# A change to a kernel

A Trainium2 kernel in raw Bass. Each change is traced through the code before it is run; then its result is given, and at the end why.

## The inputs

From the reference program:

~~~python
D_MODEL = 2048
BATCH = 1
SEQ = 256
DEPTH = 1
N_META = 16
CONV_W = D_MODEL // 2
N_CONV_GROUPS = 16
CONV_K = 3
RWKV_W = D_MODEL // 2
HEAD_N = 64
N_RWKV_HEADS = RWKV_W // HEAD_N
DECAY_LORA = 96
AAA_LORA = 96
GATE_LORA = 256
D_FF = 5632
FFN_K = 3
RMS_EPS = 1e-6
GN_EPS = 64e-5
DECAY_SCALE = math.exp(-0.5)
CONV_COLS = 3 * CONV_W
RWKV_COLS = 3 * RWKV_W + DECAY_LORA + AAA_LORA + GATE_LORA
IN_COLS = CONV_COLS + RWKV_COLS
N_MIXERS = 4
HEAD_DIM = 64
N_HEADS = D_MODEL // HEAD_DIM
N_KV_HEADS = N_HEADS // 4
GQA_GROUP = N_HEADS // N_KV_HEADS
WINDOW = 128
Q_BLOCK = 128
DIFF_HEADS = D_MODEL // (2 * HEAD_DIM)
DIFF_V_DIM = 2 * HEAD_DIM
HGRN_HEAD_DIM = 128
HGRN_HEADS = D_MODEL // HGRN_HEAD_DIM
HGRN_CHUNK = 64
IDX_HEADS = 16
IDX_DIM = 64
TOPK_MAX = 256
CONV_WIDTH = 3
NUM_BUCKETS = 32
MAX_DISTANCE = 128
N_SWA = len(range(0, DEPTH, N_MIXERS))
N_DIFF = len(range(1, DEPTH, N_MIXERS))
N_HGRN = len(range(2, DEPTH, N_MIXERS))
SWA_IN = sum(SWA_SPLITS)
def setup_inputs(seed=0):
    out = dict(first_inputs(seed))
    for name, value in second_inputs(seed + 1).items():
        if name != "x":
            out[name + "_2"] = value
    return out
def setup_inputs(seed=0):
    import zlib
    import numpy as np
    out = dict(_drawn_inputs(seed))
    spreads = {}
    factors = {'w_decay_up': 8.0, 'k_k': 7.489, 'ln_x_b': 3.223, 'swa_sinks_2': 5.346}
    for name, (base, spread) in spreads.items():
        noise = np.random.default_rng([zlib.crc32(name.encode()), seed]).standard_normal(out[name].shape)
        drawn = base * np.exp(spread * noise) if base else spread * noise
        out[name] = __import__('jax').numpy.asarray(drawn.astype(out[name].dtype))
    for name, factor in factors.items():
        out[name] = (out[name] * factor).astype(out[name].dtype)
    return out
~~~

## The kernel

This version passes the check below. Parts that the changes do not touch are left out, as marked.

~~~python
import math
from contextlib import ExitStack
import numpy as np
import concourse.bass as bass
from concourse import mybir
F32 = mybir.dt.float32
F32R = mybir.dt.float32r
ALU = mybir.AluOpType
ACT = mybir.ActivationFunctionType
P = 128
D = 2048
KT = D // P
SEQ = 256
N_META = 16
L = SEQ + N_META
D_FF = 5632
# ... lines 17 to 27 left out
LG = SEQ + 2
TG = L - LG
TU = L - SEQ
PROJECTIONS = [("w_in", 13, 8), ("w_out", 4, 8), ("gate_up", 22, 8), ("down", 4, 22),
               ("in2", 6, 8), ("out2", 4, 8), ("up2", 22, 8), ("down2", 4, 22)]
FIRST, GROUPS, CHUNKS = {}, {}, {}
_n = 0
for _name, _g, _c in PROJECTIONS:
    FIRST[_name], GROUPS[_name], CHUNKS[_name] = _n, _g, _c
# ... lines 37 to 49 left out
C = 64
# ... lines 51 to 94 left out
    def add(self):
        self.n = self.n + 1
        return self.n
    def enter(self, i, first, per_turn):
        self.start, self.per_turn = self.n, per_turn
# ... lines 100 to 102 left out
def program(nc, d):
    with ExitStack() as ctx:
# ... lines 105 to 118 left out
        wh = persistent("wh", [P, RING, 2, 512], F32R)
        wl = persistent("wl", [P, RING, 2, 512], F32R)
        vec = persistent("vec", [P, N_VEC])
        ident = persistent("ident", [P, P])
        ones = persistent("ones", [P, P])
        bones = persistent("bones", [P, P])
        rstd = persistent("rstd", [P, L])
        rstd_post = persistent("rstd_post", [P, L])
        LENT = base[0] - 4 * L
        sq = persistent("sq", [P, 2, L])
        sq_sum = persistent("sq_sum", [P, L])
        sq_last = persistent("sq_last", [P, 4, L])
# ... lines 131 to 134 left out
        sums = persistent("sums", [P, 2, 2])
        partial, spread = sums[:, 0], sums[:, 1]
        warmed = gn_eps
        R = base[0]
# ... lines 139 to 146 stand in the diff
        ych = region("ych", [P, RT, LG], 82816, F32R)
        ycl = region("ycl", [P, RT, LG], 91072, F32R)
        cum = region("cum", [P, RT, L], 99328)
        pe1 = region("pe1", [P, RT, C + 1], 108032)
# ... lines 151 to 196 left out
        gt = region("gt", [P, 4, LG], 52224)
        cv = region("cv", [P, 4, SEQ], 56352)
        sg = region("sg", [P, 4, SEQ], 60448)
        ut = region("ut", [P, 4, SEQ], 64544)
# ... lines 201 to 227 left out
        ps = ctx.enter_context(nc.psum_tensor("ps", [P, 8, 512], F32))
# ... lines 229 to 237 left out
        x_high, x_low, h_ready = sem("x_high"), sem("x_low"), sem("h_ready")
        sq_ready, sq_added = sem("sq_ready"), sem("sq_added")
        last_sq, gained, eps_ready = sem("last_sq"), sem("gained"), sem("eps_ready")
# ... lines 241 to 243 left out
        group_read = sem("group_read")
        cv_ready, sg_ready, av_ready, act_high, act_low = (sem("cv_ready"), sem("sg_ready"), sem("av_ready"),
                                                           sem("act_high"), sem("act_low"))
        dve_step, z_edge_zero = sem("dve_step"), sem("z_edge_zero")
# ... lines 248 to 274 left out
        ups_ready = sem("ups_ready")
# ... lines 276 to 281 left out
        G0, n = {}, 0
        for name, groups, _ in PROJECTIONS:
            G0[name] = n
# ... lines 285 to 288 left out
        def over(ap, tiles):
            return ap.unsqueeze(1).broadcast_to([ap.shape[0], tiles, ap.shape[1]])
        SUMS = [("w_in", L), ("w_out", LG), ("gate_up", LG), ("down", SEQ),
                ("in2", SEQ), ("out2", SEQ), ("up2", SEQ)]
        SUM = {name: s for s, (name, _) in enumerate(SUMS)}
        TOKENS = dict(SUMS)
# ... lines 295 to 301 stand in the diff
            if name in OUTPUTS:
                return [(0, 0, 0, n)]
            first = min(n, 512 - n)
            return [(0, n, 0, first)] + ([(1, n, first, n - first)] if first < n else [])
        def x_halves(name):
            if name == "up2":
                return x2[:, :, 0], x2[:, :, 1]
            if name == "gate_up":
                return xh[:, :, TG:L], xl[:, :, TG:L]
            return xh, xl
        def token_parts(name):
            parts = -(-TOKENS[name] // P)
            m = TOKENS[name] // parts
            return [(b, m * b, m) for b in range(parts)]
        root_column, inverse_column = root[:, 0:3], root[:, 4:7]
        XSPLIT = {"w_in": 0, "gate_up": 1, "in2": 2, "up2": 3}
        PAIRS = D_FF // 512
# ... lines 319 to 344 left out
        def _(sp):
# ... lines 346 to 352 left out
            for name, groups, chunks in PROJECTIONS:
                weights = d[name]
                first = FIRST[name]
                if first == 0:
# ... lines 357 to 368 left out
                    for n in range(RING, 4 * RING):
# ... lines 370 to 374 left out
                        for dst, src, sem_of in later[0:2]:
                            sp.dma_start(dst[:], d[src]).then_inc(sem_of, 16)
                        later = later[2:]
                        if n == 3 * RING - 1:
                            sp.dma_start(vec[:, KT:N_VEC], d["vec"][:, KT:N_VEC]).then_inc(vec_rest, 16)
# ... lines 380 to 389 left out
        def _(pool):
# ... lines 391 to 395 left out
            pool.memset(sq_last[:, 0, 0:P], 1.0).then_inc(spare_ready, 1)
            pool.wait_ge(eps_ready, 2)
            for s, (name, n) in enumerate(SUMS):
                q0 = SQ0[name]
                def add(k, slot):
                    pool.wait_ge(sq_ready, q0 + k + 1)
                    pool.wait_ge(sq_added, q0 + k)
                    pool.tensor_tensor(sq_sum[:, 0:n], sq_sum[:, 0:n], sq[:, slot, 0:n], ALU.add).then_inc(sq_added, 1)
# ... lines 404 to 414 stand in the diff
                    pool.wait_ge(nsinks_ready, 1)
                    for i in range(N_PAIRS):
                        first = 8 * (i // 4) + i % 4
                        if i >= 2:
# ... lines 419 to 421 left out
                if s:
                    continue
# ... lines 424 to 439 left out
        def _(act):
            def high(n, slot):
                if not isinstance(n, int):
                    act.wait_ge(landed[slot], (n - slot) * (16 // RING) + 16)
                    act.wait_ge(chunk_used, n - (RING - 1))
                else:
                    act.wait_ge(landed[slot], 16 * (n // RING + 1))
                    if n >= RING:
                        act.wait_ge(chunk_used, n - RING + 1)
                act.activation(wh[:, slot], raw[:, slot], ACT.Copy).then_inc(high_ready, 1)
            def highs(first, count, slot=0):
                if isinstance(first, int):
                    count = clamp(first, count)
                for c in range(count):
                    high(first + c, (slot + c) % RING)
            def clamp(first, count):
                return max(0, min(count, N_CHUNKS - first))
            def square(src, index, n):
                if index >= 2:
                    act.wait_ge(sq_added, index - 1)
                act.activation(sq[:, index % 2, 0:n], src, ACT.Square).then_inc(sq_ready, 1)
            def take_root(name):
                act.wait_ge(ss_done, SUM[name] + 1)
                if name in OUTPUTS:
# ... lines 464 to 468 left out
                    act.wait_ge(row_again, OUTPUTS.index(name) + 1)
# ... lines 470 to 474 left out
            def x_tile(name, k, t0, gain):
                n = TOKENS[name]
                act.activation(x_halves(name)[0][:, k, 0:n], h[:, k, t0:t0 + n], ACT.Copy, scale=vcol(gain, k)).then_inc(x_high, 1)
                if FIRST[name]:
                    square(h[:, k, t0:t0 + n], SQ0[name] + k, n)
            def opening(name, tile):
                first = FIRST[name]
                for c in range(8):
                    tile(2 * c)
                    if c == 0 and first == 0:
                        act.wait_ge(half_landed, 16)
                        act.activation(wh[:, 0, 0], raw[:, 0, 0], ACT.Copy).then_inc(half_high, 1)
# ... lines 487 to 491 left out
                    if c == 0:
                        act.wait_ge(landed[0], 16)
                        act.activation(wh[:, 0, 1], raw[:, 0, 1], ACT.Copy).then_inc(high_ready, 1)
# ... lines 495 to 497 left out
                    else:
                        highs(4 + c - 3, 1, (c - 3) % RING)
                if first:
                    highs(first + 16, 1)
                    take_root(name)
                    highs(first + 17, 2, 1)
                else:
                    for k in range(KT):
                        square(h[:, k], k, L)
                        if k in (3, 7, 11):
                            highs(9 + k // 4, 1, (9 + k // 4) % RING)
                    highs(12, 4)
                    take_root(name)
            def mix_group(name, g, src, n):
                if g == 3:
                    x = OUTPUTS.index(name)
                    for k in range(4):
                        if k < 3:
# ... lines 516 to 525 stand in the diff
                    act.wait_ge(chunk_used, FIRST[name] + (g + 1) * CHUNKS[name])
                    act.activation(second[:], ps[:, b:b + 4, SEQ:2 * SEQ], ACT.Copy).then_inc(second_ready, 1)
                act.wait_ge(group_read, G0[name] + g + 1)
                for k in range(4 * g, 4 * g + 4):
                    square(src[:, k, :], SQ0[name] + k, n)
                act.wait_ge(sq_ready, SQ0[name] + 4 * g + 4)
                for k in range(4 * g, 4 * g + 4):
                    act.activation(src[:, k, :], src[:, k, :], ACT.Copy, scale=vcol(POST_GAIN[name], k)).then_inc(gained, 1)
            def kept(name):
                return min(FIRST[name] + 4 * CHUNKS[name] + RING - 1, N_CHUNKS)
            def plain(name, evacuate, skipped=0, stops={}, ahead=0, late=0):
                first, per = FIRST[name], CHUNKS[name]
# ... lines 538 to 559 left out
            def more(first, count):
                slot = first % RING
# ... lines 562 to 565 left out
            act.dma_start(vec[:, 0:KT], d["vec"][:, 0:KT]).then_inc(vec_landed, 16)
# ... lines 567 to 603 left out
            act.activation(rkr[:], kn[:], ACT.Square).then_inc(pre_act, 1)
# ... lines 605 to 696 left out
            def residual_tile(name, k, t0, gain, base):
                act.wait_ge(h_ready, base + k + 1)
                x_tile(name, k, t0, gain)
            def feed_forward(name, block2):
# ... lines 701 to 710 left out
                def low_halves(p, half):
                    act.wait_ge(chunk_used, p * 16 + (first + 8 + 8 * half))
                    act.wait_ge(group_read, p * 2 + (G0[name] + half - 1))
                    act.wait_ge(rstd_ready, SUM[name] + 1)
                    act.activation(ups[half][:], ps[:, 4 * half:4 * half + 4, SEQ:2 * SEQ], ACT.Copy).then_inc(ups_ready, 1)
                def pair(p):
                    if block2:
                        highs(p * 16 + (first + 12), 1)
                        low_halves(p, 0)
                        highs(p * 16 + (first + 13), 2, 1)
                        gated(p)
                        highs(p * 16 + (first + 15), 6, 3)
                        low_halves(p, 1)
                        highs(p * 16 + (first + 21), 3, 1)
# ... lines 725 to 731 stand in the diff
                gated(0)
                highs(first + 20, 4)
                activated(0)
                highs(first + 24, 4)
                with act.Fori(1, PAIRS) as p:
# ... lines 737 to 741 left out
            opening("in2", lambda k: residual_tile("in2", k, TU, "norm0", 16))
            act.dma_start(sinks[:], d["sinks"]).then_inc(sinks_landed, 16)
            act.wait_ge(bias_stored, 16)
            act.wait_ge(x_high, 48)
            bias_src = bass.AP(scratch.tensor, 0, [[1, P], [384, N_HEADS], [1, SEQ]])
            act.dma_start(bias[:], bias_src).then_inc(bias_landed, 16)
            highs(FIRST["in2"] + 19, 6, 3)
# ... lines 749 to 790 left out
            opening("up2", lambda k: residual_tile("up2", k, TU, "norm2", 32))
            feed_forward("up2", True)
            act.wait_ge(chunk_used, FIRST["down2"])
# ... lines 794 to 797 left out
            def square_rows(g, t):
                if g + t:
                    act.wait_ge(squared, 2 * g + t)
                act.activation(spent[:], ps[:, 2 * g + t, :], ACT.Square, accum_out=squares[:, t, g:g + 1]).then_inc(squared, 1)
            def squares_of_rows(g):
                if g < 3:
                    act.wait_ge(chunk_used, FIRST["down2"] + (g + 1) * CHUNKS["down2"])
# ... lines 805 to 824 left out
        def _(dve):
            steps = Count()
            def half_split(kk):
                dve.tensor_tensor(wl[:, 0, kk], raw[:, 0, kk], wh[:, 0, kk].bitcast(F32), ALU.subtract).then_inc((half_low, low_ready)[kk], 1)
            def low(n, slot):
                dve.wait_ge(high_ready, n + 1)
                dve.tensor_tensor(wl[:, slot], raw[:, slot], wh[:, slot].bitcast(F32), ALU.subtract).then_inc(low_ready, 1)
            def lows(first, count, slot=0):
                for c in range(count):
                    low(first + c, (slot + c) % RING)
            def clamp(first, count):
                return max(0, min(count, N_CHUNKS - first))
            def more(first, count):
                slot = first % RING
# ... lines 839 to 841 left out
            def inverse_root(name, dst):
                s, n = SUM[name], TOKENS[name]
                dve.wait_ge(root_ready, s + 1)
                dve.reciprocal(dst[:, 0:n], root[:, 0:n]).then_inc(rstd_ready, 1)
                dve.wait_ge(rstd_ready, s + 1)
            def inverse_column_of(name):
                dve.wait_ge(root_ready, SUM[name] + 1)
                b, _, m = token_parts(name)[-1]
                dve.reciprocal(inverse_column[0:m, 0:b + 1], root_column[0:m, 0:b + 1]).then_inc(column_ready, 1)
                dve.wait_ge(row_done, OUTPUTS.index(name) + 1)
            def x_low_tile(name, k, t0, gain):
                n = TOKENS[name]
                dve.wait_ge(x_high, 16 * XSPLIT[name] + k + 1)
# ... lines 855 to 905 left out
            def group_full(name, g):
                ahead = {("w_out", 0): 4, ("in2", 0): 6}.get((name, g), 0)
                dve.wait_ge(chunk_used, FIRST[name] + (g + 1) * CHUNKS[name] + ahead)
# ... lines 909 to 920 left out
            def z_read(g):
# ... lines 922 to 925 left out
                if g == 6:
                    dve.tensor_tensor(z[:, 24:26, 1:L + 1], ps[:, 0:2, 0:L], over(rstd[:, 0:L], 2), ALU.mult).then_inc(front_read, 1)
                    dve.tensor_tensor(z[:, 26:28, 1:L + 1], ps[:, 2:4, 0:L], over(rstd[:, 0:L], 2), ALU.mult).then_inc(group_read, 1)
# ... lines 929 to 931 left out
            def z_shift(g):
# ... lines 933 to 935 left out
                dve.tensor_tensor(zd[:], z[:, 4 * g:4 * g + 4, 0:L], z[:, 4 * g:4 * g + 4, 1:L + 1],
                                  ALU.subtract).then_inc(dve_step, 1)
                dve.wait_ge(dve_step, steps.add())
# ... lines 939 to 947 left out
            def keys_by_rate():
# ... lines 949 to 953 left out
                last.then_inc(dve_step, 1)
                dve.wait_ge(dve_step, steps.add())
# ... lines 956 to 964 left out
            def inverse_lengths(c, half):
# ... lines 966 to 968 left out
                dve.tensor_scalar(part, part, 1e-12, None, ALU.max).then_inc(dve_step, 1)
                dve.wait_ge(dve_step, steps.add())
                dve.reciprocal(part, part).then_inc(dve_step, 1)
                steps.add()
            def unit_keys(c):
                n, t0 = CHUNK_LENGTHS[c], T0[c]
                dve.wait_ge(dve_step, steps.n)
                dve.scalar_tensor_tensor(kn[:, :, t0:t0 + n], kn[:, :, t0:t0 + n], -1.0, rkr[:, :, t0:t0 + n], ALU.mult,
                                         ALU.mult).then_inc(dve_step, 1)
                dve.wait_ge(dve_step, steps.add())
                dve.scalar_tensor_tensor(b_[:, :, t0:t0 + n], kn[:, :, t0:t0 + n], -1.0, b_[:, :, t0:t0 + n], ALU.mult,
                                         ALU.mult).then_inc(keys_ready, 1)
            def factors(c):
                n, t0 = CHUNK_LENGTHS[c], T0[c]
                dst = fac[c % 2]
# ... lines 984 to 1038 left out
            def conv_read(s):
# ... lines 1040 to 1044 left out
                if part == 2:
# ... lines 1046 to 1048 left out
                    dve.tensor_tensor(bg[:, 0:2], ps[:, 0:2, 2:LG + 2], over(rstd[:, TG:L], 2), ALU.mult).then_inc(front_read, 1)
                    dve.tensor_tensor(bg[:, 2:4], ps[:, 2:4, 2:LG + 2], over(rstd[:, TG:L], 2), ALU.mult).then_inc(group_read, 1)
                else:
                    if half:
                        dve.wait_ge(taps_done, half)
                    dst = hg if part else cg
                    dve.tensor_tensor(dst[:, 0:2], ps[:, 0:2, 0:LG + 2], over(rstd[:, TG - 2:L], 2), ALU.mult).then_inc(front_read, 1)
                    dve.tensor_tensor(dst[:, 2:4], ps[:, 2:4, 0:LG + 2], over(rstd[:, TG - 2:L], 2), ALU.mult).then_inc(group_read, 1)
# ... lines 1057 to 1061 left out
            def conv_rest(s):
                for age in range(4):
# ... lines 1064 to 1067 left out
                    if part == 1 and age == 0:
                        dve.wait_ge(group_read, g + 1)
                        dve.tensor_tensor(cg[:], cg[:], hg[:], ALU.mult).then_inc(dve_step, 1)
                        conv_step[0] = steps.add()
                    elif part == 1 and age == 1:
                        dve.wait_ge(dve_step, conv_step[0])
                        for j in range(4):
                            last = dve.tensor_scalar(cc[:, j], cg[:, j, 0:LG], vcol("conv_w", 4 * half + j), None, ALU.mult)
                        last.then_inc(dve_step, 1)
                        conv_step[0] = steps.add()
                    elif part == 1:
                        tap = age - 1
                        dve.wait_ge(dve_step, conv_step[0])
# ... lines 1081 to 1086 left out
                        else:
                            last.then_inc(dve_step, 1)
# ... lines 1089 to 1103 left out
            def level_matrix(c, l):
                if l == 2:
                    dve.wait_ge(tt_ready, level(c, 0))
                dve.tensor_tensor(am[l % 2][:], ga[:], over(lmask[:, l], RT), ALU.mult).then_inc(am_ready, 1)
            def bonus_keys(c):
# ... lines 1109 to 1111 left out
                dve.tensor_tensor(zr, zr, r_k, ALU.mult).then_inc(dve_step, 1)
                dve.wait_ge(dve_step, steps.add())
# ... lines 1114 to 1118 left out
            def inverse_spread(c, half):
                part = ysq[c][:, TILE_HALF[half], 0:CHUNK_LENGTHS[c]]
                dve.wait_ge(yroot_ready, c + 1)
                dve.reciprocal(part, part).then_inc(dve_step, 1)
                steps.add()
            def unit_y(c):
                n, t0 = CHUNK_LENGTHS[c], T0[c]
                dve.wait_ge(dve_step, steps.n)
                dve.tensor_tensor(kn[:, :, t0:t0 + n], kn[:, :, t0:t0 + n], ysq[c][:, :, 0:n], ALU.mult).then_inc(yn_ready, 1)
            def gated_bonus(t0, t1, landed_bonuses):
# ... lines 1129 to 1133 left out
                last.then_inc(dve_step, 1)
                steps.add()
            def gated(t0, t1, units):
                out = yg[:, :, t0 - TG:t1 - TG]
                dve.wait_ge(yn_ready, units)
                dve.tensor_tensor(out, kn[:, :, t0:t1], gatew[:, :, t0 - TG:t1 - TG], ALU.mult).then_inc(dve_step, 1)
                dve.wait_ge(dve_step, steps.add())
                dve.tensor_tensor(out, out, z[:, 20:28, 1 + t0:1 + t1], ALU.add).then_inc(yg_ready, 1)
            for c in range(N_RC):
# ... lines 1143 to 1148 left out
                dve.tensor_tensor(grk[:], grams(6)[:, :, 1], over(gmask[:, 1], RT), ALU.mult).then_inc(k_masked, 1)
                dve.wait_ge(gram_done, 2 * c + 2)
                dve.tensor_tensor(am[0][:], grams(4)[:, :, 0], over(lmask[:, 0], RT), ALU.mult).then_inc(am_ready, 1)
                dve.tensor_copy(ga[:], grams(4)[:, :, 0]).then_inc(dve_step, 1)
                ga_step = steps.add()
                dve.tensor_tensor(grb[:], grams(4)[:, :, 1], over(gmask[:, 1], RT), ALU.mult).then_inc(b_masked, 1)
                if c == 0:
                    z_shift(6)
                dve.wait_ge(dve_step, ga_step)
# ... lines 1158 to 1164 left out
                dve.tensor_tensor(tn[:], bank(7), over(identc[:], RT), ALU.add).then_inc(tn_ready, 1)
                dve.tensor_tensor(tt[:], bank(6), over(identc[:], RT), ALU.add).then_inc(tt_ready, 1)
# ... lines 1167 to 1218 left out
                if c < LAST:
                    dve.wait_ge(s_done, c + 1)
                    ends = pend[:, c].rearrange("p (b f) -> p b f", b=2).unsqueeze(3).broadcast_to([P, 2, 4, C])
                    if c:
                        dve.wait_ge(st_ready, c)
                        dve.tensor_tensor(by_half(st[:]), by_half(st[:]), halves(4), ALU.add).then_inc(dve_step, 1)
                        dve.wait_ge(dve_step, steps.add())
# ... lines 1226 to 1245 left out
            dve.tensor_tensor(yrl[:, :, TA - TG:LG], yg[:, :, TA - TG:LG], yrh[:, :, TA - TG:LG].bitcast(F32),
                              ALU.subtract).then_inc(y_low, 1)
            refill(s + 1)
            def mix_out(name, dst, n):
# ... lines 1250 to 1259 stand in the diff
                        return
                    group_full(name, g)
                    if name in WIDE:
                        dve.wait_ge(second_ready, 3 * WIDE.index(name) + g + 1)
                        dve.tensor_tensor(dst[:, 4 * g:4 * g + 4, :], banks(g, 0, n), second[:], ALU.add).then_inc(group_read, 1)
                        return
                    dve.tensor_copy(dst[:, 4 * g:4 * g + 4, :], banks(g, 0, n)).then_inc(group_read, 1)
# ... lines 1267 to 1269 left out
            dve.wait_ge(group_read, G0["gate_up"])
            dve.wait_ge(h_again, 16)
            def residual(src, n, t0, k, count, row=None):
                tiles, row = src[:, k:k + count, 0:n], over(rstd_post[:, 0:n] if row is None else row, count)
                dve.tensor_tensor(tiles, tiles, row, ALU.mult).then_inc(dve_step, 1)
                dve.wait_ge(dve_step, steps.add())
                dst = h[:, k:k + count, t0:t0 + n]
                dve.tensor_tensor(dst, dst, tiles, ALU.add).then_inc(h_ready, count)
            def residual_pairs(name, src, n, t0, gain):
                base = 16 * (XSPLIT[name] - 1)
                def pair(c):
                    if c == 0:
                        dve.wait_ge(gained, 3 * base // 4 + 12)
                        residual(src, n, t0, 0, 1, ps[:, 3, 0:n])
                        residual(src, n, t0, 1, 1, ps[:, 3, 0:n])
                        dve.wait_ge(rstd_ready, 2 * XSPLIT[name])
# ... lines 1286 to 1295 stand in the diff
                for j in range(4):
                    dve.tensor_scalar(dst[:, j], gt[:, j, 0:SEQ], vcol(taps, tile0 + j), None, ALU.mult).then_inc(dve_step, 1)
                    t[j] = steps.add()
                between(0)
                for tap in (1, 2):
                    if tap == 2:
                        between(1)
                    for j in range(4):
                        dve.wait_ge(dve_step, t[j])
                        ins = dve.scalar_tensor_tensor(dst[:, j], gt[:, j, tap:tap + SEQ],
                                                       vcol(taps, tile0 + (stride * tap + j)), dst[:, j],
                                                       ALU.mult, ALU.add)
                        if done is not None and tap == 2 and j == 3:
                            ins.then_inc(done, 1)
                        else:
                            ins.then_inc(dve_step, 1)
                            t[j] = steps.add()
            def feed_forward(name, block2):
# ... lines 1314 to 1325 stand in the diff
                    def between(x):
                        if opened and x:
                            lows(first + 18, 2, 2)
                            return
                        lows(p * 16 + (first + (17 if opened else 13) + x), 1, 1 + x)
                    dve.wait_ge(chunk_used, p * 16 + (first + (14 if opened else 8)))
                    if not (isinstance(p, int) and p + P0 == 0):
# ... lines 1333 to 1339 stand in the diff
                    convolve(cv, p * 4, "conv_ffn2" if block2 else "conv_ffn", 2 * FT if block2 else FT, between,
                             cv_ready)
                def upped(p):
                    def between(x):
                        lows(p * 16 + (first + 21 + x), 1, 1 + x)
                    dve.wait_ge(chunk_used, p * 16 + (first + 16))
                    if block2:
                        if isinstance(p, int) and p == 0:
                            dve.tensor_tensor(gt[:, :, 2:2 + SEQ], ps[:, 4:8, 0:SEQ], over(rstd[:, 0:SEQ], 4),
# ... lines 1349 to 1360 stand in the diff
                    dve.tensor_tensor(av[:], sg[:], ut[:], ALU.mult).then_inc(av_ready, 1)
                def split(p):
                    dve.wait_ge(av_ready, p + P0 + 1)
# ... lines 1364 to 1370 stand in the diff
                    lows(p * 16 + (first + 15), 6, 3)
                    upped(p)
                    lows(p * 16 + (first + 23), 1, 3)
                    split(p)
# ... lines 1375 to 1381 left out
                with dve.Fori(1, PAIRS) as p:
                    steps.enter(p, 1, per_turn)
                    pair(p)
                    steps.leave(PAIRS - 1)
# ... lines 1386 to 1389 left out
            dve.wait_ge(group_read, G0["in2"])
# ... lines 1391 to 1436 left out
            for i in range(N_PAIRS + 2):
# ... lines 1438 to 1441 left out
                if i < N_PAIRS:
# ... lines 1443 to 1445 left out
                    if i % 4 == 0:
                        dve.wait_ge(group_read, G0["in2"] + 3 + i // 4)
# ... lines 1448 to 1461 left out
            dve.wait_ge(group_read, G0["up2"])
# ... lines 1463 to 1469 left out
            def gained_rows(g):
                if g < 3:
# ... lines 1472 to 1476 left out
                    if g == 2:
                        dve.wait_ge(squared, 6)
                        dve.tensor_reduce(partial[:], squares[:, :, 0:3], mybir.AxisListType.X, ALU.add).then_inc(dve_step, 1)
                        dve.wait_ge(dve_step, steps.add())
# ... lines 1481 to 1495 left out
        def _(pe):
# ... lines 1497 to 1500 left out
            def last_group(name, moving, n):
                per = CHUNKS[name]
                n0 = FIRST[name] + 3 * per
                pe.wait_ge(group_read, G0[name] + 2)
                for c in range(per):
                    pe.wait_ge(low_ready, n0 + c + 1)
                    slot = (n0 + c) % RING
# ... lines 1508 to 1510 left out
                    for kk, m in order:
                        k = 2 * c + kk
                        hi, lo = moving(k)
                        out = ps[:, 4 + m, 0:n]
                        w_high, w_low = wh[:, slot, kk, m * P:(m + 1) * P], wl[:, slot, kk, m * P:(m + 1) * P]
                        pe.matmul(out, w_high, hi, start=(k == 0), stop=False)
                        pe.matmul(out, w_high, lo, start=False, stop=False)
                        last = pe.matmul(out, w_low, hi, start=False, stop=(k == 2 * per - 1))
# ... lines 1519 to 1521 left out
            def chunks_of(name, n0, slot0, parity, moving, n, rows, before=None, whole=True):
                per = CHUNKS[name]
                for c in rows:
                    if whole:
                        pe.wait_ge(low_ready, n0 + (c - rows[0] + 1))
# ... lines 1527 to 1540 stand in the diff
                            pe.matmul(out, w_high, hi, start=(k == 0), stop=False)
                            pe.matmul(out, w_high, lo, start=False, stop=False)
                            last = pe.matmul(out, w_low, hi, start=False, stop=(k == 2 * per - 1))
                    last.then_inc(chunk_used, 1)
            def spare(b, count):
                for _ in range(count):
                    pe.matmul(ps[:, b, 3 * P:4 * P], ones[:], ones[:], start=True, stop=True)
            def square_sum(name):
                output = name in OUTPUTS
                if output:
# ... lines 1551 to 1563 stand in the diff
                        last = pe.matmul(ps[:, b, col:col + n], ones[:], sq_sum[:, t:t + n], start=True, stop=True)
                last.then_inc(ss_done, 1)
                if output:
                    spare(3, 3)
                    pe.wait_ge(column_ready, OUTPUTS.index(name) + 1)
                    for row_bank, done in ((3, row_done), (2, row_again)):
                        for b, t, m in token_parts(name):
# ... lines 1571 to 1574 left out
            def whole(name, moving, halves, n, before):
                for parity in range(2):
                    pe.wait_ge(group_read, G0[name] + parity - 1)
                    group(name, parity, parity, moving, n, None if parity else before)
                pe.wait_ge(group_read, G0[name] + 1)
# ... lines 1580 to 1591 left out
            def tile_ready(name):
                return lambda k: pe.wait_ge(x_low, 16 * XSPLIT[name] + k + 1)
# ... lines 1594 to 1665 left out
            def fill(s):
                for x in FILL[s]:
# ... lines 1668 to 1681 left out
                    for m in range(4):
# ... lines 1683 to 1685 left out
                        w_high, w_low = wh[:, n % RING, kk, m * P:(m + 1) * P], wl[:, n % RING, kk, m * P:(m + 1) * P]
# ... lines 1687 to 1944 left out
            chunks_of("w_out", FIRST["w_out"] + 4, 0, 1, y_of, LG, range(0, 4))
            pe.wait_ge(y_low, 4)
            chunks_of("w_out", FIRST["w_out"] + 8, 0, 0, y_of, LG, range(4, 8))
            chunks_of("w_out", FIRST["w_out"] + 12, 0, 1, y_of, LG, range(4, 8))
            pe.wait_ge(group_read, G0["w_out"] + 1)
# ... lines 1950 to 1952 left out
            def feed_forward(name):
                n = TOKENS[name]
                r0 = G0[name]
                high, low = x_halves(name)
                def x_gate(k):
                    return high[:, k, 0:n], low[:, k, 0:n]
                def x_up(k):
                    return high[:, k, n - SEQ:n], low[:, k, n - SEQ:n]
# ... lines 1961 to 1967 stand in the diff
                    pe.wait_ge(group_read, 2 * p + r0)
                    group(name, 2 * p + 1, 1, second, SEQ)
            def down(name, p0):
                whole(name, lambda k: (act2[:, k], None), lambda k: (act2[:, k, 0], act2[:, k, 1]), SEQ,
# ... lines 1972 to 1975 left out
            def in2_piece(g, c0, c1):
                n0 = FIRST["in2"] + 8 * g + c0
                chunks_of("in2", n0, n0 % RING, 0, x_of(SEQ), SEQ, range(c0, c1))
            pe.wait_ge(group_read, G0["in2"] + 1)
            in2_piece(2, 0, 8)
            pe.wait_ge(group_read, G0["in2"] + 2)
# ... lines 1982 to 1985 left out
            def fill_attention(part):
                for x in part:
# ... lines 1988 to 1990 left out
                    if x < 48:
                        g, k = 3 + x // 16, x % 16
                        if k == 0:
                            pe.wait_ge(group_read, G0["in2"] + g)
                        hi, lo = xh[:, k, 0:SEQ], xl[:, k, 0:SEQ]
                    else:
                        k = x - 48
                        if k == 0:
                            pe.wait_ge(group_read, G0["out2"])
                        pe.wait_ge(o_low, k + 1)
                    for m in range(4):
                        w_high, w_low = wh[:, n % RING, kk, m * P:(m + 1) * P], wl[:, n % RING, kk, m * P:(m + 1) * P]
# ... lines 2003 to 2011 left out
            def scores(i):
# ... lines 2013 to 2015 left out
                if i % 4 == 1:
                    pe.wait_ge(group_read, G0["in2"] + 3 + g2)
# ... lines 2018 to 2063 left out
            pe.wait_ge(group_read, G0["out2"] + 1)
# ... lines 2065 to 2068 left out
            def turn_h(t):
                pe.wait_ge(group_read, G0["down2"])
                pe.wait_ge(h_ready, 48)
# ... lines 2072 to 2078 left out
            for g in range(4):
                if g < 2:
                    pe.wait_ge(group_read, G0["down2"] - 1)
# ... lines 2082 to 2087 left out
                for c, kk, t in order:
                    n = FIRST["down2"] + g * per + c
                    slot = n % RING
# ... lines 2091 to 2095 left out
                    if g == 0 and t == 0:
                        pe.wait_ge(act_low, PAIRS + k // 4 + 1)
# ... lines 2098 to 2119 left out
def _constants():
    i = np.arange(P)
    same_head = (i[:, None] // C == i[None, :] // C).astype(np.float32)
    src, dst = i[:, None] % C, i[None, :] % C
# ... lines 2124 to 2142 left out
def kernel(**inputs):
# ... lines 2144 to 2151 left out
    for half in range(2):
# ... lines 2153 to 2156 left out
    up2 = a["ffn_w_up_2"][0].reshape(D, 2, -1, 512).transpose(0, 2, 1, 3).reshape(D, -1)
# ... lines 2158 to 2188 left out
~~~

## The check

Each version is built for the chip and then run in the instruction-level simulator with its race detector on. The run must end, and the outputs must be finite and agree with the reference within bounds. A version can fail by a data race, a semaphore race, a deadlock, NaN or inf, wrong values, a read of memory that it has not written, or a refusal by the build. The simulator fills memory that was never written with NaN and refuses most reads of bytes that still belong to an earlier tile. The race detector takes semaphore waits and drains, with what follows from them, as order. Queue order serves between TensorE's matmuls and transposes, except in the row-tile case below; on another engine it does not order a compute instruction's write after an earlier compute instruction's read, whatever the distance. It also counts as data races, when nothing orders them, two engines on one PSUM bank and 32-partition quadrant, reads included; two matmuls from different row tiles of one tiling mode into one bank and quadrant; and two Pool instructions in which different Q7 cores both read or both write the same 16 partitions, the cores being counted from each operand's start partition. A wait on an engine's compute instruction covers its earlier compute instructions. Most reads of SBUF or PSUM bytes last written under another tensor's name are refused, padding included.

## Change 1, to the kernel above

~~~diff
--- before.py
+++ after.py
@@ -139,8 +139,8 @@
         def region(name, shape, offset, dt=F32):
             return at(name, shape, dt, R + offset)
         h = region("h", [P, KT, L], 0)
-        xh = region("xh", [P, KT, L], 17408, F32R)
-        xl = region("xl", [P, KT, L], 34816, F32R)
+        xx = region("xx", [P, 2, KT, L], 17408, F32R)
+        xh, xl = xx[:, 0], xx[:, 1]
         x2 = region("x2", [P, KT, 2, SEQ], 17408, F32R)
         second = region("second", [P, 4, SEQ], 34816)
         z = region("z", [P, 28, L + 1], 52224)
@@ -295,7 +295,7 @@
         OUTPUTS = ("w_out", "down", "out2")
         POST_GAIN = {"w_out": "g_post_mix", "down": "g_post_ffn", "out2": "norm1"}
         WIDE = ("down", "out2")
-        SQUARES = {name: KT - 2 if name in OUTPUTS else KT for name in SUM}
+        SQUARES = {name: KT - 3 if name in OUTPUTS else KT for name in SUM}
         SQ0 = {name: sum(SQUARES[x] for x, _ in SUMS[:s]) for name, s in SUM.items()}
         def sum_parts(name):
             n = TOKENS[name]
@@ -404,11 +404,14 @@
                 pool.wait_ge(sq_ready, q0 + 1)
                 if s:
                     pool.wait_ge(ss_done, s)
-                pool.tensor_copy(sq_sum[:, 0:n], sq[:, 0, 0:n]).then_inc(sq_added, 1)
-                add(1, 1)
+                even, odd = q0 % 2, 1 - q0 % 2
+                pool.tensor_copy(sq_sum[:, 0:n], sq[:, even, 0:n]).then_inc(sq_added, 1)
+                add(1, odd)
                 with pool.Fori(1, SQUARES[name] // 2) as i:
-                    add(2 * i, 0)
-                    add(2 * i + 1, 1)
+                    add(2 * i, even)
+                    add(2 * i + 1, odd)
+                if SQUARES[name] % 2:
+                    add(SQUARES[name] - 1, even)
                 if name == "in2":
                     pool.wait_ge(sinks_landed, 16)
                     pool.tensor_scalar(nsinks[:], sinks[:], -1.0, None, ALU.mult).then_inc(nsinks_ready, 1)
@@ -516,10 +519,10 @@
                             act.wait_ge(tile_done, 3 * x + k + 1)
                         else:
                             act.wait_ge(chunk_used, FIRST[name] + 4 * CHUNKS[name])
-                        if k < 2:
-                            square(ps[:, 4 + k, 0:n], SQ0[name] + KT - 4 + k, n)
+                        if k == 0:
+                            square(ps[:, 4, 0:n], SQ0[name] + KT - 4, n)
                         else:
-                            act.activation(sq_last[:, k - 2, 0:n], ps[:, 4 + k, 0:n], ACT.Square).then_inc(last_sq, 1)
+                            act.activation(sq_last[:, k - 1, 0:n], ps[:, 4 + k, 0:n], ACT.Square).then_inc(last_sq, 1)
                     return
                 if name in WIDE:
                     b = 4 * (g % 2)
@@ -725,7 +728,9 @@
                     else:
                         highs(p * 16 + (first + 12), 3)
                         gated(p)
-                        highs(p * 16 + (first + 15), 9, 3)
+                        highs(p * 16 + (first + 15), 6, 3)
+                        low_halves(p, 1)
+                        highs(p * 16 + (first + 21), 3, 1)
                     activated(p)
                     highs(p * 16 + (first + 24), 4)
                 highs(first + 19, 1, 3)
@@ -1250,10 +1255,10 @@
                 def evacuate(g):
                     if g == 3:
                         for k in range(4):
-                            if k < 2:
-                                dve.wait_ge(sq_ready, SQ0[name] + KT - 4 + k + 1)
+                            if k == 0:
+                                dve.wait_ge(sq_ready, SQ0[name] + KT - 3)
                             else:
-                                dve.wait_ge(last_sq, 2 * OUTPUTS.index(name) + k - 1)
+                                dve.wait_ge(last_sq, 3 * OUTPUTS.index(name) + k)
                             last = dve.tensor_scalar(dst[:, 4 * g + k, :], ps[:, 4 + k, 0:n], vcol(POST_GAIN[name], 4 * g + k),
                                                      None, ALU.mult)
                         last.then_inc(group_read, 1)
@@ -1286,10 +1291,10 @@
                     for k in (2 * c, 2 * c + 1):
                         dve.wait_ge(h_ready, base + k + 1)
                         x_low_tile(name, k, t0, gain)
+                    if c == 1:
+                        lows(FIRST[name] + 3, 1, 3)
                     if c < 7:
                         residual(src, n, t0, 2 * c + 2, 2)
-                    if c == 0:
-                        lows(FIRST[name] + 3, 1, 3)
                 return pair
             def convolve(dst, tile0, taps, stride, between, done=None):
                 t = [0] * 4
@@ -1314,12 +1319,11 @@
                 first = FIRST[name]
                 P0 = PAIRS if block2 else 0
                 n = TOKENS[name]
-                def joined(p, half):
-                    dst = gt[:, :, 2:2 + SEQ]
-                    dve.wait_ge(ups_ready, p * 2 + (half - 1))
+                def joined(p, half, dst):
+                    dve.wait_ge(ups_ready, p * 2 + (PAIRS + half - 2) if block2 else p)
                     dve.tensor_tensor(dst, ps[:, 4 * half:4 * half + 4, 0:SEQ], ups[half][:], ALU.add).then_inc(group_read, 1)
                     dve.wait_ge(group_read, p * 2 + (G0[name] + 1 + half))
-                    dve.tensor_tensor(dst, dst, over(rstd[:, 0:SEQ], 4), ALU.mult).then_inc(dve_step, 1)
+                    dve.tensor_tensor(dst, dst, over(rstd[:, n - SEQ:n], 4), ALU.mult).then_inc(dve_step, 1)
                     dve.wait_ge(dve_step, steps.add())
                 def gated(p):
                     opened = isinstance(p, int) and p == 0
@@ -1333,7 +1337,7 @@
                         dve.wait_ge(sg_ready, p + P0)
                     off = 2 if block2 else 0
                     if block2 and not opened:
-                        joined(p, 0)
+                        joined(p, 0, gt[:, :, 2:2 + SEQ])
                     else:
                         dve.tensor_tensor(gt[:, :, off:off + n], ps[:, 0:4, 0:n], over(rstd[:, 0:n], 4), ALU.mult).then_inc(group_read, 1)
                         dve.wait_ge(group_read, p * 2 + (G0[name] + 1))
@@ -1349,12 +1353,15 @@
                                               ALU.mult).then_inc(group_read, 1)
                             dve.wait_ge(group_read, p * 2 + (G0[name] + 2))
                         else:
-                            joined(p, 1)
+                            joined(p, 1, gt[:, :, 2:2 + SEQ])
                         convolve(ut, p * 4 + FT, "conv_ffn2", 2 * FT, between)
                         dve.wait_ge(dve_step, steps.n)
                     else:
-                        dve.tensor_tensor(ut[:], ps[:, 4:8, 0:SEQ], over(rstd[:, 2:2 + SEQ], 4), ALU.mult).then_inc(group_read, 1)
-                        dve.wait_ge(group_read, p * 2 + (G0[name] + 2))
+                        if isinstance(p, int) and p == 0:
+                            dve.tensor_tensor(ut[:], ps[:, 4:8, 0:SEQ], over(rstd[:, 2:2 + SEQ], 4), ALU.mult).then_inc(group_read, 1)
+                            dve.wait_ge(group_read, p * 2 + (G0[name] + 2))
+                        else:
+                            joined(p, 1, ut[:])
                         between(0)
                         between(1)
                     dve.wait_ge(sg_ready, p + P0 + 1)
@@ -1364,7 +1371,7 @@
                     dve.wait_ge(act_high, p + P0 + 1)
                     dve.tensor_tensor(actl[:, bass.ds(p * 4, 4), :], av[:], acth[:, bass.ds(p * 4, 4), :].bitcast(F32),
                                       ALU.subtract).then_inc(act_low, 1)
-                per_turn = 25 if block2 else 11
+                per_turn = 25 if block2 else 12
                 def pair(p):
                     lows(p * 16 + (first + 12), 1)
                     gated(p)
@@ -1527,14 +1534,27 @@
                     slot = (slot0 + c - rows[0]) % RING
                     for kk in range(2):
                         k = 2 * c + kk
+                        hi, lo = moving(k)
+                        if before and lo is not None and FIRST[name] and k == 0:
+                            pe.wait_ge(x_high, 16 * XSPLIT[name] + 1)
+                            for w in (wh, wl):
+                                for m in range(4):
+                                    if m == 3:
+                                        pe.wait_ge(h_ready, 16 * (XSPLIT[name] - 1) + 2)
+                                    pe.matmul(ps[:, 4 * parity + m, 0:n], w[:, slot, 0, m * P:(m + 1) * P], hi, start=(w is wh),
+                                              stop=False)
+                            before(0)
+                            for m in range(4):
+                                last = pe.matmul(ps[:, 4 * parity + m, 0:n], wh[:, slot, 0, m * P:(m + 1) * P], lo, start=False,
+                                                 stop=False)
+                            continue
                         if before:
                             before(k)
-                        hi, lo = moving(k)
                         for m in range(4):
                             out = ps[:, 4 * parity + m, 0:n]
                             w_high, w_low = wh[:, slot, kk, m * P:(m + 1) * P], wl[:, slot, kk, m * P:(m + 1) * P]
                             if lo is None:
-                                pe.matmul(ps[:, 4 * parity + m, :], w_high, hi.rearrange("p s n -> p (s n)"),
+                                pe.matmul(ps[:, 4 * parity + m, :].rearrange("p (s n) -> p s n", s=2), w_high, hi,
                                           start=(k == 0), stop=False)
                                 last = pe.matmul(out, w_low, hi[:, 0], start=False, stop=(k == 2 * per - 1))
                                 continue
@@ -1551,13 +1571,14 @@
                     pe.wait_ge(group_read, G0[name] + 3)
                 if output:
                     x = OUTPUTS.index(name)
-                    for k in range(2):
-                        pe.wait_ge(last_sq, 2 * x + k + 1)
+                    for k in range(3):
+                        pe.wait_ge(last_sq, 3 * x + k + 1)
                         for b, t, m in token_parts(name):
-                            pe.matmul(ps[0:m, b, 0:1], sq_last[:, k, t:t + m], ones[:, 0:1], start=(k == 0), stop=False)
-                    pe.wait_ge(sq_added, SQ0[name] + SQUARES[name])
-                    for b, t, m in token_parts(name):
-                        last = pe.matmul(ps[0:m, b, 0:1], sq_sum[:, t:t + m], ones[:, 0:1], start=False, stop=True)
+                            last = pe.matmul(ps[0:m, b, 0:1], sq_last[:, k, t:t + m], ones[:, 0:1], start=(k == 0), stop=(k == 2))
+                        if k == 1:
+                            pe.wait_ge(sq_added, SQ0[name] + SQUARES[name])
+                            for b, t, m in token_parts(name):
+                                pe.matmul(ps[0:m, b, 0:1], sq_sum[:, t:t + m], ones[:, 0:1], start=False, stop=False)
                 else:
                     pe.wait_ge(sq_added, SQ0[name] + SQUARES[name])
                     for b, col, t, n in sum_parts(name):
@@ -1961,7 +1982,9 @@
                 def x_both(k):
                     return x2[:, k], None
                 open_two(name, (x_gate, x_up), (n, SEQ))
-                first, second = (x_both, x_both) if name == "up2" else (x_gate, x_up)
+                def x_up_both(k):
+                    return xx[:, :, k, TU:L], None
+                first, second = (x_both, x_both) if name == "up2" else (x_gate, x_up_both)
                 with pe.Fori(1, PAIRS) as p:
                     pe.wait_ge(group_read, 2 * p + (r0 - 1))
                     group(name, 2 * p, 0, first, n)
~~~

### Trace

1. Hunks in order:
 - `xx` [P,2,KT,L] replaces `xh`/`xl`, which become views of it.
 - `SQUARES` for outputs goes from 14 to 13, which shifts `SQ0`.
 - Pool's sum loop takes its slots from `q0 % 2` and gains a tail add.
 - ACT group 3 sends tile 12 through `sq` and tiles 13-15 through `sq_last` slots 0-2.
 - ACT block 1 pairs gain `low_halves(p, 1)`, which touches banks 4-7, `ups[1]` and `ups_ready`.
 - DVE's evacuate waits follow the new counts.
 - `lows(FIRST+3)` moves in `residual_pairs`.
 - `joined` gains a destination and a new `ups_ready` value, and `per_turn` goes from 11 to 12.
 - PE opens k=0 with high products before the low half, and the two-half matmul output becomes 3-D.
 - `square_sum` is reordered.
 - `x_up_both` feeds block 1's up groups.

2. Space for `xx`: 2·16·272·4 = 34816 bytes from 17408, ending at 52224, where `z` and `gt` begin. The old pair covered exactly the same bytes. `second` (34816) and `x2` (17408) still alias it, and each is written under its own name before its shown reads. In2's `x_tile` rewrites columns 0:256 under `xx`, and PE reads `xh[:, k, 0:SEQ]`. Nothing is left stale.

3. Square counts. `SQ0` becomes w_in 0, w_out 16, gate_up 29, down 45, in2 58, out2 74, up2 87. ACT writes slot `index % 2`. For down (45), k=0 is in slot 1, and Pool has `even = 1`, `odd = 0`, so they agree. `Fori(1, 6)` runs i=1..5 and adds k=2..11; the tail adds k=12. That makes 13. For 16 squares, `Fori(1, 8)` reaches k=15 and there is no tail. ACT at index 57 waits `sq_added >= 56`, so index 55 in the same slot has been consumed.

4. Could Pool overwrite `sq_sum` before PE has read it? Pool waits `ss_done >= s`. In the new `square_sum` the `ss_done` increment sits on the k==2 matmul, issued after the `sq_sum` matmuls. The Trainium skill's TensorE page states that MATMULs start and complete in program order, so the increment covers that read.

5. Group 3. ACT increments `last_sq` three times per output. For output x, DVE waits `sq_ready >= SQ0+13` for bank 4 and `last_sq >= 3x+k` for banks 5-7, so k=1 needs 3x+1. PE reads slots 0..2 after 3x+1..3x+3. ACT writes slot `k - 1`, and the tensor has four. The next output's overwrites follow ACT's `take_root` wait on `ss_done`. In each PSUM column the order is start at k=0, then k=1, then `sq_sum`, then stop at k=2; token part b has its own bank. No second start clears a partial sum. PE's wait on `sq_added` depends on tile 12's square, which ACT issues before the last ones, so no cycle forms.

6. Up matmuls in block 1. `xx[:, :, k, TU:L]` has shape [P,2,256] with columns 16:272. The old `x_up` was `high[:, k, 2:258]` of a view starting at TG=14, the same columns. The output bank viewed as [P,2,256] holds 512 fp32, one bank, and the moving size is 512. The step of 4352 elements fits 16 bits. The first half gets high·high plus wl·high, and the second half gets wh·low. `joined` adds the halves, then multiplies by `rstd[:, 2:258]`, since n=258. The three products match the former sum.

7. Counts for `ups_ready`. Block 1 increments once for each of p=1..10, so DVE's wait on p is right. In block 2 the wait at p=1, half 0 is 2+11-2 = 11, then 12; at p=10, half 1 it is 30. The total is 10+20 = 30. For `group_read`, `joined(p, 1)` waits G0+2p+2, the number including its own increment.

8. Is `ups[1]` or its bank reused too early? ACT waits `chunk_used >= first+16p+16`, when up p is complete, and `group_read >= G0+2p`, when the previous `joined` has read `ups[1]`. PE's next up group waits `group_read >= 2(p+1)+r0`, which DVE signals after `ups_ready`. ACT and DVE therefore do not meet on banks 4-7. The address of `ups` is in left-out lines; block 2 already uses it beside `h`, `gt` and the activations, but its exact overlap in block 1 is not visible.

9. Deadlock in the new ACT order? High number 20 of a pair waits `chunk_used` first+16p+17, the first chunk of the next gate group. PE needs `group_read >= 2p+r0+1` for that, which `gated(p)` gives before `upped(p)`. DVE's `lows(+15, 6, 3)` also precedes `joined`. ACT then does `low_halves` and the highs for 21-23, which DVE's `between` consumes. On p=10 the chunks from 16 on belong to `down`; its chunk 0 needs only early activations and `group_read` G0[down]-1, already met by the gate read. It progresses.

10. `dve_step`: block 1's convolve makes 12 instructions, one going to `cv_ready`, hence 11. `joined` adds one, giving 12, which is the new `per_turn`. Block 2 keeps 25.

11. Opening at k=0. PE now waits only `x_high` for tile 0 before writing banks 0-2. Bank 3 still holds the row that DVE reads for residual tiles 0 and 1. The line `pe.wait_ge(h_ready, 16 * (XSPLIT[name] - 1) + 2)` precedes m==3. The values are 2, 18 and 34, matching bases 0, 16 and 32, and both residuals increment after their bank 3 reads. Bank 2's row is waited for through `row_again` in ACT's `take_root`; its read is in left-out lines, but the old `x_low` wait reached ACT through the same `x_high` increment, so that order is no weaker.

12. Products at k=0: wh·hi starts, wl·hi follows, then `before(0)` and wh·lo. `low_ready` for the chunk is awaited earlier under `whole`. The `continue` leaves k=1 to set `last` for `chunk_used`. `XSPLIT[name]` has keys for gate_up, in2 and up2; the shown w_out calls pass no `before`, and down has `lo is None`, so neither reaches the lookup there.

13. The moved `lows(FIRST+3, 1, 3)`: before and after, residuals for tiles 0..3 have been issued when DVE waits on `high_ready`. It now also follows x_low 2 and 3. High FIRST+3 needs its chunk `landed` and `chunk_used >= FIRST`, and ACT's tiles 2 and 3 need h tiles already produced and, for the squares between them, Pool's `sq_added`. PE's first chunks need earlier lows. No cycle shows in the printed lines.

14. No fault is found. The riskiest new access is PE's early start on banks 0-3 at k=0, closed for bank 3 by the `h_ready` wait and for the others by `x_high`. What remains is the unseen placement of `ups[1]` and the body of `open_two`. The forecast is that the version passes.

Verdict before the run: it passes the check (chance of passing: 79 in 100).

### Result

The version passed the check. It also gave the right result on a Trainium2 chip.

## Why change 1 passed

A near version failed with a data race:

~~~text
PsumBankConflict: PSUM bank conflict (core 0): PE WRITE(ps) and the earlier DVE READ(ps) both use PSUM bank 3, partitions 0-31, and nothing orders them: the earlier instruction is DVE instruction #485 and engine PE is only synchronized with DVE instructions through #484.
Prior Instruction I-4044 : DVE TensorTensor out=[dt.float32@mix_set+258:[[4128, 128], [1, 258]]] in=[dt.float32@mix_set+258:[[4128, 128], [1, 258]], dt.float32@ps_set+1536:[[4096, 128], [1, 258]]] op=AluOpType.mult  update:S[dve_step]++1
[cut]
~~~

From that version to this one:

~~~diff
--- before.py
+++ after.py
@@ -1540,4 +1540,6 @@
                             for w in (wh, wl):
                                 for m in range(4):
+                                    if m == 3:
+                                        pe.wait_ge(h_ready, 16 * (XSPLIT[name] - 1) + 2)
                                     pe.matmul(ps[:, 4 * parity + m, 0:n], w[:, slot, 0, m * P:(m + 1) * P], hi, start=(w is wh),
                                               stop=False)
~~~

The easiest break was PE's early opening at k=0. PE now waits only for `x_high` of tile 0 before the first high products, but bank 3 still holds the row that DVE reads in `residual(src, n, t0, 0, 1, ps[:, 3, 0:n])` and again for tile 1. `x_high` for tile 0 follows ACT's `h_ready` wait for tile 0 only.

The near version lacked the wait at `m == 3`. Its message names a DVE multiply reading `ps_set+1536`, which is 3·512, bank 3, over 258 columns, and writing `mix_set+258`, the second tile. PE was ordered with DVE only through #484 while that read was #485. #484 is likely tile 0's add.

`pe.wait_ge(h_ready, 16 * (XSPLIT[name] - 1) + 2)` closes it: for gate_up the value is 2, signalled by tile 1's add, which DVE issues only after its `dve_step` wait on that multiply. Before the change `before(k)` waited `x_low`, which DVE raises in `pair` after both residuals.

The deciding rule is PSUM's: no two engines on one bank and quadrant unordered. The check, the message and the Trainium skill's PSUM page agree.

The trace in hindsight. The forecast was right, and step 11 decided it: it found the bank 3 reads and the `h_ready` values 2, 18 and 34, which recount correctly. One detail of step 9 is false: `between` consumes only the highs 21 and 22, and `lows(p * 16 + (first + 23), 1, 3)` after `upped(p)` takes 23; its conclusion is not affected. Recounts agree for `SQ0` (16, 29, 45, 58, 74, 87), the `Fori(1, 6)` sum of 13 squares, the `ups_ready` values 11 and 30, the step of 4352 elements and `per_turn` 12.

Step 8 left the address of `ups` open and step 11 the read behind `row_again`, both on left-out lines; step 14 also left `open_two` open. The pass in the simulator and the right result on the chip settle these for this version as run.

To carry over. When a change moves a matmul ahead of a wait that it used to follow, list every engine's reads of each PSUM bank it writes which that wait covered, and check that the new wait reaches the last of them, not just the first tile's.
